# A change to a kernel

A Trainium2 kernel in Tile for eight cores. Each change is traced through the code before it is run; then its result is given, and at the end why.

## The inputs

From the reference program:

~~~python
D_MODEL = 1024
BATCH = 1
SEQ = 1024
DEPTH = 1
HEAD_DIM = 64
A_GROUPS = 12
A_WIDTH = A_GROUPS * HEAD_DIM
A_CHUNK = 128
B_BLOCKS = 12
B_WIDTH = 768
B_BLOCK_DIM = B_WIDTH // B_BLOCKS
B_CONV = 4
RG_C = 8.0
C_HEADS = 12
C_WIDTH = C_HEADS * HEAD_DIM
C_CONFIGS = ((128, 1), (512, 4), (2048, 16))
ATT_BLOCK = 128
N_BUCKETS = 32
MAX_DISTANCE = 2048
N_BRANCH = 3
D_FF = 2816
FFN_CONV = 3
EPS = 1e-6
NEG_INF = -1e30
IN_COLS = 2 * A_WIDTH + 2 * B_WIDTH + 3 * C_WIDTH + N_BRANCH * D_MODEL
kernel_name = "hybrid_gated_parallel_mixers"
_first_inputs = setup_float32
~~~

The reference program's inputs, by name, type and shape, before any split over the cores:

~~~text
x: bfloat16 [1, 1024, 1024]
c: bfloat16 [1, 1024]
w_ada: bfloat16 [1, 1024, 6144]
b_ada: bfloat16 [1, 6144]
norm1: bfloat16 [1, 1024]
w_in: bfloat16 [1, 1024, 8448]
a_ln: bfloat16 [1, 768]
a_ws: bfloat16 [1, 12, 128, 128]
a_bs: bfloat16 [1, 12, 128]
b_conv_w: bfloat16 [1, 4, 768]
b_conv_b: bfloat16 [1, 768]
b_wa: bfloat16 [1, 12, 64, 64]
b_ba: bfloat16 [1, 768]
b_wx: bfloat16 [1, 12, 64, 64]
b_bx: bfloat16 [1, 768]
b_lam: bfloat16 [1, 768]
rel_table: bfloat16 [32, 12]
p_a: bfloat16 [1, 768, 1024]
p_b: bfloat16 [1, 768, 1024]
p_c: bfloat16 [1, 768, 1024]
w_out: bfloat16 [1, 1024, 1024]
norm2: bfloat16 [1, 1024]
f_wgate: bfloat16 [1, 1024, 2816]
f_wup: bfloat16 [1, 1024, 2816]
f_conv_w: bfloat16 [1, 3, 2816]
f_conv_b: bfloat16 [1, 2816]
f_wdown: bfloat16 [1, 2816, 1024]
final_norm: bfloat16 [1024]
~~~

## The kernel

This version passes the check below.

~~~python
import math
import numpy as np
import ml_dtypes
import concourse.bass as bass
from concourse import mybir
BF = mybir.dt.bfloat16
F32 = mybir.dt.float32
AF = mybir.ActivationFunctionType
OP = mybir.AluOpType
C8 = ("core_a", "core_b", "hbm")
GROUPS = [list(range(8))]
EPS = 1e-6
U_LEN = 1152
def input_shard_spec():
    return {
        "x": (None, C8, None),
        "f_wgate": (None, None, C8),
        "f_wup": (None, None, C8),
        "f_conv_w": (None, None, C8),
        "f_conv_b": (None, C8),
    }
def _bucket(dist):
    max_exact = 16
    d = np.maximum(dist, 1).astype(np.float32)
    large = max_exact + (np.log(d / max_exact) / np.log(2048 / max_exact) * 16).astype(np.int32)
    large = np.minimum(large, 31)
    return np.where(dist < max_exact, dist, large).astype(np.int32)
def _consts():
    bf = ml_dtypes.bfloat16
    y = np.arange(U_LEN)
    d = 1023 - y
    c = ((d >= 0) & (d <= 128)).astype(int) + ((d >= 0) & (d <= 512) & (d % 4 == 0)) + ((d >= 0) & (d % 16 == 0))
    b = _bucket(np.maximum(d, 0))
    oh = np.zeros((128, U_LEN), np.float32)
    ok = c > 0
    oh[b[ok], y[ok]] = 1.0
    lc = np.where(ok, np.log(np.maximum(c, 1)), 0.0).astype(np.float32)
    hi = lc.astype(bf).astype(np.float32)
    mid = (lc - hi).astype(bf).astype(np.float32)
    lo = (lc - hi - mid).astype(bf).astype(np.float32)
    oh[32], oh[33], oh[34] = hi, mid, lo
    oh[35] = np.where(ok, 0.0, -1e30)
    ident = np.eye(128, dtype=np.float32)
    tri = np.triu(np.ones((128, 128), np.float32))
    ind = np.zeros((128, 768), np.float32)
    for g in range(12):
        ind[g, g * 64:(g + 1) * 64] = 1.0
    ones = np.ones((128, 128), np.float32)
    main = np.concatenate([ident, tri, ones, ident[::-1]], axis=1).astype(bf)
    side = np.concatenate([oh, ind], axis=1)[:36].astype(bf)
    return main, side
def kernel(tc, ins, outs):
    nc = tc.nc
    main_c, side_c = _consts()
    main_d = nc.inline_tensor(main_c, name="main_tab")
    side_d = nc.inline_tensor(side_c, name="side_tab")
    u_d = nc.dram_tensor("u_scratch", [2, U_LEN], F32)
    g2_d = nc.dram_tensor("g2_scratch", [1024], F32)
    x = ins["x"]
    out = outs[0]
    w_in = ins["w_in"][0].rearrange("(k p) n -> p k n", p=128)
    w_ada = ins["w_ada"][0].rearrange("(p j) n -> p j n", j=8)
    g = nc.gpsimd
    sy = nc.sync
    def after(dma, on):
        tc.add_manual_dep(dma.ins, on.ins.name, mybir.DependencyInfo(mybir.DependencyClass.Sync, mybir.DependencyReason.DATA), reason="hold back")
        return dma
    def bcast(dst, src, name, **pat):
        with tc.collective(replica_groups=GROUPS, shared_outs=[dst], sems=1, stream=name) as cc:
            (recv,) = cc.sems
            n = cc.remote_dma_broadcast_einops(dst, src, remote_sem=recv, **pat)
            cc.wait_inc(recv, n, acquire=[dst])
            return cc.last_trigger
    def a2a(dst, src, name):
        pat = "R p S f -> S p R f" if len(dst.shape) == 3 else "R p S b f -> S p R b f"
        return bcast(dst, src, name, rearrange=pat)
    def ag(dst, src, name):
        pat = "R p f -> S p R f" if len(dst.shape) == 3 else "R p b f -> S p R b f"
        return bcast(dst, src, name, repeat=pat)
    with tc.sbuf_pool(name="pers", bufs=1) as pers, \
            tc.psum_pool(name="ps_mm", bufs=2) as psm, \
            tc.psum_pool(name="ps_s", bufs=2) as pss, \
            tc.psum_pool(name="ps_t", bufs=2) as pst, \
            tc.manual_schedule(engines={mybir.EngineType.PE, mybir.EngineType.Activation, mybir.EngineType.DVE, mybir.EngineType.SP}):
        def mm_tile(shape=(128, 512), dt=F32):
            return psm.tile(list(shape), dt, name="mm", tag="mm")
        def big_tile(shape, dt=F32):
            return pss.tile(list(shape), dt, name="sps", tag="s")
        def t_tile(shape, dt=F32):
            return pst.tile(list(shape), dt, name="tps", tag="t")
        xo = pers.tile([128, 1024], BF, name="xo")
        sy.dma_start(xo[:], x[0, :, :])
        con = pers.tile([128, 512], BF, name="con")
        sy.dma_start(con[:], main_d[:, :])
        cT = pers.tile([128, 8], BF, name="cT")
        nc.scalar.dma_start(cT[:], ins["c"][:, :].rearrange("o (p j) -> p (o j)", j=8))
        ident, tri, ones, flip = (con[:, i * 128:(i + 1) * 128] for i in range(4))
        vra = pers.tile([32, 128], BF, name="vra")
        vr = pers.tile([32, 128], BF, name="vr")
        nc.vector.memset(vra[:], 0.0)
        nc.vector.memset(vr[:], 0.0)
        nc.scalar.dma_start(vra[0:8, :], ins["norm1"][0].rearrange("(k p) -> k p", p=128))
        pidS = nc.sync.partition_id()
        hpS = pidS % 6
        bs = pers.tile([12, 128], BF, name="bs")
        vr2 = pers.tile([4, 384], BF, name="vr2")
        nc.vector.memset(vr2[:], 0.0)
        ind = pers.tile([12, 768], BF, name="ind")
        g.dma_start(vr2[0:3, 0:352], ins["f_conv_w"][0])
        g.dma_start(vr2[3:4, 0:352], ins["f_conv_b"][:, :])
        g.dma_start(vr[8:16, :], ins["norm2"][0].rearrange("(k p) -> k p", p=128))
        mhalf = pers.tile([128, 8], F32, name="mhalf")
        nc.vector.memset(mhalf[:], -0.5)
        epsc = pers.tile([128, 1], F32, name="epsc")
        nc.vector.memset(epsc[:], EPS)
        vca = pers.tile([128, 32], F32, name="vca")
        vc = pers.tile([128, 32], F32, name="vc")
        vf = pers.tile([128, 3, 4], F32, name="vf")
        adaL = pers.tile([128, 6], F32, name="adaL")
        ada1 = pers.tile([128, 8, 2], F32, name="ada1")
        ada2 = pers.tile([128, 8, 4], F32, name="ada2")
        adaf = ada2[:].rearrange("p r i -> p (r i)")
        G1, SH2, SC2, G2 = (adaf[:, 8 * i:8 * i + 8] for i in range(4))
        SH1, SC1 = (ada1[:].rearrange("p r i -> p (r i)")[:, 8 * i:8 * i + 8] for i in range(2))
        s1 = pers.tile([128, 8], F32, name="s1")
        s2 = pers.tile([128, 8], F32, name="s2")
        g1h = pers.tile([128, 8], F32, name="g1h")
        sp4 = pers.tile([128, 2], F32, name="sp4")
        hb = pers.tile([128, 2], F32, name="hb")
        xTo = pers.tile([128, 8, 128], F32, name="xTo")
        identf = pers.tile([128, 128], F32, name="identf")
        wsT = pers.tile([128, 12, 128], BF, name="wsT")
        BB = pers.tile([128, 2, 1024], F32, name="BB", tag="BB")
        relx = pers.tile([36, 2], BF, name="relx")
        wab = pers.tile([128, 2, 128], BF, name="wab")
        aln = pers.tile([128, 768], BF, name="aln")
        fnb = pers.tile([128, 1024], BF, name="fnb")
        qz = pers.tile([128, 2, 1024], BF, name="qz", tag="QZ")
        wp = pers.tile([128, 3, 6, 1024], BF, name="wp", tag="A")
        wo = pers.tile([128, 8, 1024], BF, name="wo", tag="WO")
        wg = pers.tile([128, 8, 352], BF, name="wg")
        wu = pers.tile([128, 8, 352], BF, name="wu")
        adst = pers.tile([128, 8, 192], BF, name="adst")
        gdst = pers.tile([128, 8, 3, 128], BF, name="gdst")
        gflat = gdst[:].rearrange("p r j t -> p (r j) t")
        bdst = pers.tile([128, 8, 128], BF, name="bdst")
        cdst = pers.tile([128, 8, 128], BF, name="cdst")
        tr = pers.tile([128, 2, 1024], F32, name="tr", tag="TM")
        vln = pers.tile([128, 768], BF, name="vln")
        oa = pers.tile([128, 768], BF, name="oa")
        oT = pers.tile([128, 2, 6, 128], BF, name="oT")
        st6 = pers.tile([128, 2, 6], F32, name="st6")
        mv = pers.tile([128, 2], F32, name="mv")
        ra = pers.tile([128, 1], F32, name="ra")
        x0 = pers.tile([128, 1], F32, name="x0")
        nc.vector.memset(relx[:], 1.0)
        nc.vector.memset(wab[:], 0.0)
        nc.vector.memset(qz[64:128, 0, :], 0.0)
        nc.vector.memset(qz[0:64, 1, :], 0.0)
        with tc.sbuf_pool(name="ph1", bufs=1) as ph1:
            xnT = ph1.tile([128, 8, 1024], BF, name="xnT")
            wB = [ph1.tile([128, 8, 128], BF, name=f"wB{j}", tag=f"wB{j}") for j in range(4)]
            wT = ph1.tile([128, 8, 320], BF, name="wT")
            wG = ph1.tile([128, 8, 384], BF, name="wG")
            wsn = ph1.tile([128, 12, 128], BF, name="wsn")
            cond = ph1.tile([128, 8], BF, name="cond")
            with tc.sbuf_pool(name="ph0", bufs=1) as ph0:
                wada = ph0.tile([128, 8, 256], BF, name="wada")
                sy.dma_start(wada[:], w_ada[:, :, bass.ds(pidS * 256, 256)])
                xA = [ph0.tile([128, 8, 4, 128], BF, name=f"xA{i}") for i in range(2)]
                def load_b(j):
                    return sy.dma_start(wB[j][:], w_in[:, :, bass.ds(hpS * 128 + 1536 + 768 * j, 128)])
                sy.dma_start(vra[8:10, :], ins["b_ada"][:, bass.ds(pidS * 256, 256)].rearrange("o (s c) -> (o s) c", c=128))
                load_b(0)
                sy.dma_start(vr[22:26, :], ins["b_conv_w"][0, :, bass.ds(hpS * 128, 128)])
                for i, nm in enumerate(("b_conv_b", "b_ba", "b_bx", "b_lam")):
                    sy.dma_start(vr[26 + i:27 + i, :], ins[nm][:, bass.ds(hpS * 128, 128)])
                sy.dma_start(vr[18:22, :], ins["b_ada"][:, bass.ds(pidS * 512 + 2048, 512)].rearrange("o (s c) -> (o s) c", c=128))
                sy.dma_start(relx[0:32, :], ins["rel_table"][:, bass.ds(hpS * 2, 2)])
                for w, nm in enumerate(("b_wa", "b_wx")):
                    for j in range(2):
                        sy.dma_start(wab[64 * j:64 * j + 64, w, 64 * j:64 * j + 64],
                                     ins[nm][0, bass.ds(hpS * 2 + j, 1), :, :].rearrange("o i j -> i (o j)"))
                nc.scalar.preload_act_table_set("natural_log_exp_and_others")
                junk = ph0.tile([128, 1024], BF, name="junk")
                ssq = ph0.tile([128, 4], F32, name="ssq")
                nc.scalar.activation(junk[:, 0:512], xo[:, 0:512], AF.Square, accum_out=ssq[:, 0:1])
                nc.vector.scalar_tensor_tensor(junk[:, 512:], xo[:, 512:], 1.0, xo[:, 512:], op0=OP.mult, op1=OP.mult, accum_out=ssq[:, 1:2])
                nc.vector.tensor_tensor(ssq[:, 2:3], ssq[:, 0:1], ssq[:, 1:2], op=OP.add)
                nc.scalar.activation(ssq[:, 3:4], ssq[:, 2:3], AF.Ln, bias=epsc[:], scale=1.0 / 1024)
                nc.scalar.activation(ssq[:, 3:4], ssq[:, 3:4], AF.Exp, scale=-0.5)
                th = ph0.tile([128, 8], F32, name="th")
                nc.vector.tensor_scalar(th[:], cT[:], -80.0, None, op0=OP.max)
                nc.scalar.activation(th[:], th[:], AF.Exp, scale=-1.0)
                xs = ph0.tile([128, 1024], BF, name="xs")
                nc.vector.tensor_scalar(xs[:], xo[:], ssq[:, 3:4], None, op0=OP.mult)
                nc.vector.tensor_scalar(th[:], th[:], 1.0, None, op0=OP.add)
                nc.vector.reciprocal(th[:], th[:])
                nc.vector.tensor_tensor(cond[:], cT[:], th[:], op=OP.mult)
                xT = ph0.tile([128, 8, 128], BF, name="xT")
                tps = t_tile((128, 8, 128), BF)
                trig = []
                for hf in range(2):
                    sl = slice(4 * hf, 4 * hf + 4)
                    for k in range(4 * hf, 4 * hf + 4):
                        nc.tensor.transpose(tps[:, k, :], xs[:, k * 128:(k + 1) * 128], ident)
                    if hf == 0:
                        nc.vector.tensor_copy(xT[:, sl, :], tps[:, sl, :])
                    else:
                        nc.scalar.activation(xT[:, sl, :], tps[:, sl, :], AF.Copy)
                    trig.append(ag(xA[hf][:], xT[:, sl, :], f"X{hf}"))
                    if hf == 0:
                        vps = mm_tile((128, 32), BF)
                        nc.tensor.transpose(vps[:], vra[:], ident[0:32, 0:32])
                        nc.vector.tensor_copy(vca[:], vps[:])
                        aps = mm_tile((128, 8))
                        for s in range(2):
                            for j in range(8):
                                nc.tensor.matmul(aps[:, s:s + 1], lhsT=wada[:, j, s * 128:(s + 1) * 128], rhs=cond[:, j:j + 1], start=j == 0, stop=j == 7)
                        nc.vector.tensor_tensor(adaL[:, 0:2], aps[:, 0:2], vca[:, 8:10], op=OP.add)
                        ag(ada1[:], adaL[:, 0:2], "ada1")
                ps = big_tile((128, 1024), BF)
                for k in range(8):
                    nc.tensor.transpose(ps[:, k * 128:(k + 1) * 128], xo[:, k * 128:(k + 1) * 128], ident)
                nc.scalar.activation(xTo[:].rearrange("p k t -> p (k t)"), ps[:], AF.Copy)
                nc.vector.scalar_tensor_tensor(s1[:], SC1, 1.0, vca[:, 0:8], op0=OP.add, op1=OP.mult)
                last = trig[1]
                side = ph0.tile([36, U_LEN], BF, name="side")
                after(load_b(2), last)
                after(sy.dma_start(side[:], side_d[:, 0:U_LEN]), last)
                after(load_b(3), last)
                after(load_b(1), last)
                for i, col in enumerate((pidS * 96, pidS * 96 + 768)):
                    after(sy.dma_start(wT[:, :, 96 * i:96 * i + 96], w_in[:, :, bass.ds(col, 96)]), last)
                after(sy.dma_start(wT[:, :, 192:320], w_in[:, :, bass.ds(hpS * 128 + 4608, 128)]), last)
                def wpart(b, hf):
                    nm = ("p_a", "p_b", "p_c")[b]
                    return lambda: sy.dma_start(wp[:, b, 3 * hf:3 * hf + 3], ins[nm][0].rearrange("(k p) n -> p k n", p=128)[:, 3 * hf:3 * hf + 3])
                def wopart(hf):
                    return lambda: sy.dma_start(wo[:, 4 * hf:4 * hf + 4], ins["w_out"][0].rearrange("(k p) n -> p k n", p=128)[:, 4 * hf:4 * hf + 4])
                wada2 = []
                def load_ada2():
                    for j in range(4):
                        wada2.append(ph1.tile([128, 2, 512], BF, name=f"wadb{j}", tag=f"wB{j}"))
                        d = sy.dma_start(wada2[j][:], w_ada[:, 2 * j:2 * j + 2, bass.ds(pidS * 512 + 2048, 512)])
                    return d
                after(sy.dma_start(bs[:], ins["a_bs"][0]), last)
                after(sy.dma_start(ind[:], side_d[0:12, U_LEN:]), last)
                loads = [
                    lambda: sy.dma_start(wG[:], w_in[:, :, bass.ds(pidS * 384 + 5376, 384)]),
                    lambda: sy.dma_start(wsn[:], ins["a_ws"][0].rearrange("g t s -> t g s")),
                    load_ada2,
                    lambda: sy.dma_start(aln[:], ins["a_ln"][0:1, :].broadcast_to([128, 768])),
                ] + [wpart(b, hf) for b in range(3) for hf in range(2)] + [wopart(0), wopart(1)] + [
                    lambda: sy.dma_start(wg[:], ins["f_wgate"][0].rearrange("(k p) n -> p k n", p=128)),
                    lambda: sy.dma_start(wu[:], ins["f_wup"][0].rearrange("(k p) n -> p k n", p=128)),
                    lambda: sy.dma_start(fnb[:], ins["final_norm"][:].unsqueeze(0).broadcast_to([128, 1024])),
                ]
                def more(inst, n=1):
                    for _ in range(n):
                        if loads:
                            after(loads.pop(0)(), inst)
                def modulate(k):
                    src = xA[k // 4][:, :, k % 4, :]
                    dst = xnT[:, k, :].rearrange("p (r t) -> p r t", t=128)
                    if k % 4 == 2:
                        nc.scalar.activation(dst, src, AF.Identity, bias=SH1[:, k:k + 1], scale=s1[:, k:k + 1])
                    else:
                        nc.vector.tensor_scalar(dst, src, s1[:, k:k + 1], SH1[:, k:k + 1], op0=OP.mult, op1=OP.add)
                mx = ph1
                def proj(w, n):
                    ps = mm_tile()
                    for k in range(8):
                        nc.tensor.matmul(ps[:], lhsT=w[:, k, :], rhs=xnT[:, k, n * 512:(n + 1) * 512], start=k == 0, stop=k == 7)
                    return ps
                xp = mx.tile([128, 3 + 1024], BF, name="xp")
                nc.vector.memset(xp[:, 0:3], 0.0)
                bps = [mm_tile() for n in range(2)]
                for hf in range(2):
                    for k in range(4 * hf, 4 * hf + 4):
                        modulate(k)
                    for n in range(2):
                        for k in range(4 * hf, 4 * hf + 4):
                            nc.tensor.matmul(bps[n][:], lhsT=wB[0][:, k, :], rhs=xnT[:, k, n * 512:(n + 1) * 512], start=k == 0, stop=k == 7)
                vps = t_tile((128, 32), BF)
                nc.tensor.transpose(vps[:], vr[:], ident[0:32, 0:32])
                nc.vector.tensor_copy(vc[:], vps[:])
                ps = t_tile((128, 12), BF)
                for t in range(3):
                    nc.tensor.transpose(ps[:, 4 * t:4 * t + 4], vr2[:, t * 128:(t + 1) * 128], ident[0:4, 0:4])
                nc.vector.tensor_copy(vf[:].rearrange("p t j -> p (t j)"), ps[:])
                nc.vector.tensor_copy(identf[:], ident)
                lm = ph0.tile([128, 4], F32, name="lm")
                nc.vector.tensor_scalar(lm[:, 0:1], vc[:, 29:30], -1.0, 0.0, op0=OP.mult, op1=OP.max)
                nc.vector.scalar_tensor_tensor(lm[:, 1:2], lm[:, 0:1], 2.0, vc[:, 29:30], op0=OP.mult, op1=OP.add)
                nc.scalar.activation(lm[:, 2:3], lm[:, 1:2], AF.Exp, scale=-1.0)
                nc.scalar.activation(lm[:, 3:4], lm[:, 2:3], AF.Ln, bias=1.0)
                nc.vector.tensor_tensor(lm[:, 0:1], lm[:, 0:1], lm[:, 3:4], op=OP.add)
                nc.vector.tensor_scalar(sp4[:, 0:1], lm[:, 0:1], 4.0, None, op0=OP.mult)
                nc.vector.tensor_scalar(sp4[:, 1:2], lm[:, 0:1], -4.0, None, op0=OP.mult)
                nc.vector.tensor_scalar(hb[:], vc[:, 27:29], 0.5, None, op0=OP.mult)
                nc.scalar.preload_act_table_set("exp_and_others")
                for n in range(2):
                    nc.scalar.activation(xp[:, 3 + n * 512:3 + (n + 1) * 512], bps[n][:], AF.Copy)
                us = ph0.tile([2, U_LEN], F32, name="us")
                for n in range(3):
                    ups = t_tile((2, 384))
                    nc.tensor.matmul(ups[:], lhsT=relx[:], rhs=side[:, n * 384:(n + 1) * 384], start=True, stop=True)
                    nc.vector.tensor_scalar(us[:, n * 384:(n + 1) * 384], ups[:], -1.0, None, op0=OP.mult)
                g.dma_start(u_d[:, :], us[:])
                for h in range(2):
                    g.dma_start(BB[:, h, :], bass.AP(u_d, h * U_LEN, [[1, 128], [1, 1024]]))
            with tc.sbuf_pool(name="mix", bufs=1, reuse_waits="tile") as mx:
                xb = mx.tile([128, 1024], BF, name="xb")
                c1 = mx.tile([128, 1024], F32, name="c1")
                av = mx.tile([128, 1024], F32, name="av")
                c2, xi = tr[:, 0, :], tr[:, 1, :]
                kT = mx.tile([128, 1024], BF, name="kT")
                gb = mx.tile([128, 1024], BF, name="gb")
                asrc = mx.tile([128, 8, 192], BF, name="asrc")
                vv = mx.tile([128, 8, 2, 65], BF, name="vv")
                bsrc = mx.tile([128, 8, 128], BF, name="bsrc")
                csrc = mx.tile([128, 8, 128], BF, name="csrc")
                gsrc = mx.tile([128, 8, 3, 128], BF, name="gsrc")
                nc.vector.memset(vv[:, :, :, 64:65], 1.0)
                nc.vector.tensor_scalar(c1[:], xp[:, 3:1027], vc[:, 25:26], vc[:, 26:27], op0=OP.mult, op1=OP.add)
                nc.vector.scalar_tensor_tensor(c1[:], xp[:, 2:1026], vc[:, 24:25], c1[:], op0=OP.mult, op1=OP.add)
                for n in range(2):
                    ps = proj(wB[2], n)
                    sl = slice(n * 512, (n + 1) * 512)
                    for h in range(2):
                        r_ = slice(64 * h, 64 * h + 64)
                        dst = qz[r_, h, sl].rearrange("p (b t) -> p b t", t=128)[:, :, ::-1]
                        src = ps[r_, :].rearrange("p (b t) -> p b t", t=128)
                        nc.scalar.activation(dst, src, AF.Copy, scale=-0.125)
                nc.vector.scalar_tensor_tensor(c1[:], xp[:, 1:1025], vc[:, 23:24], c1[:], op0=OP.mult, op1=OP.add)
                nc.vector.scalar_tensor_tensor(xb[:], xp[:, 0:1024], vc[:, 22:23], c1[:], op0=OP.mult, op1=OP.add)
                for n in range(2):
                    ps = proj(wB[3], n)
                    i_ = nc.scalar.activation(kT[:, n * 512:(n + 1) * 512], ps[:], AF.Copy)
                    more(i_)
                for w in range(2):
                    for n in range(2):
                        ps = t_tile((128, 512))
                        nc.tensor.matmul(ps[:], lhsT=wab[:, w, :], rhs=xb[:, n * 512:(n + 1) * 512], start=True, stop=True)
                        nc.scalar.activation(tr[:, w, n * 512:(n + 1) * 512], ps[:], AF.Tanh, bias=hb[:, w:w + 1], scale=0.5)
                def gate(b, n, chunk):
                    ps = mm_tile()
                    for k in range(8):
                        nc.tensor.matmul(ps[:], lhsT=wG[:, k, b * 128:(b + 1) * 128], rhs=xnT[:, k, n * 512:(n + 1) * 512], start=k == 0, stop=k == 7)
                        if chunk and k % 2 == 1 and k < 7:
                            yield .53
                    more(nc.scalar.activation(gsrc[:, 4 * n:4 * n + 4, b, :], ps[:].rearrange("p (s t) -> p s t", t=128), AF.Tanh, scale=0.5))
                    yield .53
                nc.scalar.activation(av[:], tr[:, 0, :], AF.Exp, bias=sp4[:, 1:2], scale=sp4[:, 1:2])
                nc.scalar.activation(c2, tr[:, 0, :], AF.Tanh, bias=sp4[:, 0:1], scale=sp4[:, 0:1])
                nc.vector.scalar_tensor_tensor(xi, tr[:, 1, :], 1.0, xb[:], op0=OP.add, op1=OP.mult)
                nc.vector.tensor_tensor(c1[:], av[:], av[:], op=OP.mult)
                nc.vector.scalar_tensor_tensor(c1[:], c1[:], 1.0, c2, op0=OP.add, op1=OP.mult)
                for n in range(2):
                    list(gate(0, n, False))
                nc.scalar.activation(c1[:], c1[:], AF.Sqrt)
                nc.vector.tensor_copy(x0[:], xi[:, 0:1])
                nc.vector.scalar_tensor_tensor(xi, c1[:], 0.5, xi, op0=OP.mult, op1=OP.mult)
                nc.vector.tensor_scalar(xi[:, 0:1], x0[:], 0.5, None, op0=OP.mult)
                nc.vector.tensor_tensor_scan(c1[:], av[:], xi, 0.0, op0=OP.mult, op1=OP.add)
                for n in range(2):
                    ps = proj(wB[1], n)
                    i_ = nc.scalar.activation(gb[:, n * 512:(n + 1) * 512], ps[:], AF.Gelu_apprx_tanh)
                    more(i_)
                nc.vector.tensor_tensor(bsrc[:].rearrange("p s t -> p (s t)"), c1[:], gb[:], op=OP.mult)
                a2a(bdst[:], bsrc[:], "B")
                for t in range(8):
                    ps = mm_tile((128, 320))
                    for k in range(8):
                        nc.tensor.matmul(ps[:], lhsT=xnT[:, k, t * 128:(t + 1) * 128], rhs=wT[:, k, :], start=k == 0, stop=k == 7)
                    i_ = nc.scalar.activation(asrc[:, t, :], ps[:, 0:192], AF.Gelu_apprx_tanh)
                    nc.scalar.activation(vv[:, t, :, 0:64], ps[:, 192:320].rearrange("p (h e) -> p h e", h=2), AF.Copy)
                    if t in (0, 3, 6):
                        more(i_)
                a2a(adst[:], asrc[:], "A")
                SP_, PB, PT, ST, OPS = {}, {}, {}, {}, {}
                at = tc.sbuf_pool(name="att", bufs=2)
                with at as at:
                    def S(qb):
                        w = (qb + 1) * 128
                        for h in range(2):
                            sps = SP_[h] = big_tile((128, 1024))
                            for n in range(0, w, 512):
                                e = min(n + 512, w)
                                nc.tensor.matmul(sps[:, n:e], lhsT=qz[:, h, qb * 128:(qb + 1) * 128], rhs=kT[:, n:e], start=True, stop=True)
                    SBT = {}
                    def TT(qb, h):
                        w = (qb + 1) * 128
                        if h == 0:
                            ST[qb] = at.tile([128, 4], F32, name="st")
                        sb = SBT[h] = at.tile([128, 1024], F32, name="sb")
                        nc.vector.tensor_tensor_reduce(sb[:, 0:w], SP_[h][:, 0:w], BB[:, h, 896 - qb * 128:1024], 1.0, 3e38, OP.add, OP.min, ST[qb][:, h:h + 1])
                    def E(qb, h):
                        w = (qb + 1) * 128
                        pb = PB[h] = at.tile([128, 1024], BF, name=f"pb{h}", bufs=1)
                        return nc.scalar.activation(pb[:, 0:w], SBT[h][:, 0:w], AF.Exp, bias=ST[qb][:, h:h + 1], scale=-1.0)
                    def T(qb, h):
                        w = (qb + 1) * 128
                        tps = t_tile((128, 1024), BF)
                        for kb in range(qb + 1):
                            nc.tensor.transpose(tps[:, kb * 128:(kb + 1) * 128], PB[h][:, kb * 128:(kb + 1) * 128], ident)
                        pt = PT[h] = at.tile([128, 1024], BF, name=f"pt{h}", bufs=1)
                        if h == 0:
                            nc.scalar.activation(pt[:, 0:w], tps[:, 0:w], AF.Copy)
                        else:
                            nc.vector.tensor_copy(pt[:, 0:w], tps[:, 0:w])
                    def PV(qb):
                        ops = t_tile((128, 2, 65))
                        for h in range(2):
                            for kb in range(qb + 1):
                                nc.tensor.matmul(ops[:, h, :], lhsT=PT[h][:, kb * 128:(kb + 1) * 128], rhs=vv[:, kb, h, :], start=kb == 0, stop=kb == qb)
                        nc.vector.reciprocal(ST[qb][:, 2:4], ops[:, :, 64])
                        nc.vector.tensor_tensor(csrc[:, qb, :].rearrange("p (h e) -> p h e", h=2), ops[:, :, 0:64],
                                                ST[qb][:, 2:4].unsqueeze(2).broadcast_to([128, 2, 64]), op=OP.mult)
                    tm2 = []
                    def filler():
                        for n in range(2):
                            yield from gate(1, n, True)
                        for i in range(2):
                            nc.vector.bn_stats(st6[:, i, :], adst[:, 4 * i:4 * i + 4, 96:192])
                        nc.vector.bn_aggr(mv[:], st6[:].rearrange("p a b -> p (a b)"))
                        nc.vector.tensor_scalar(ra[:], mv[:, 1:2], EPS, None, op0=OP.add)
                        g.tensor_tensor(ra[:], ra[:], mhalf[:, 0:1], op=OP.pow)
                        nc.vector.tensor_scalar(vln[:].rearrange("p (r c) -> p r c", c=96), adst[:, :, 96:192], mv[:, 0:1], ra[:], op0=OP.subtract, op1=OP.mult)
                        nc.vector.tensor_tensor(vln[:], vln[:], aln[:], op=OP.mult)
                        for n in range(2):
                            yield from gate(2, n, True)
                        a2a(gdst[:], gsrc[:], "G")
                        for q in range(2):
                            ps = mm_tile((128, 768), BF)
                            for i in range(6):
                                nc.tensor.transpose(ps[:, i * 128:(i + 1) * 128], wsn[:, q * 6 + i, :], ident)
                            nc.vector.tensor_tensor(wsT[:, q * 6:q * 6 + 6, :], ps[:].rearrange("p (g t) -> p g t", t=128),
                                                    tri.unsqueeze(1).broadcast_to([128, 6, 128]), op=OP.mult)
                            yield .4
                        aps2 = mm_tile((128, 8))
                        for s in range(4):
                            for j in range(8):
                                nc.tensor.matmul(aps2[:, s:s + 1], lhsT=wada2[j // 2][:, j % 2, s * 128:(s + 1) * 128], rhs=cond[:, j:j + 1], start=j == 0, stop=j == 7)
                        nc.vector.tensor_tensor(adaL[:, 2:6], aps2[:, 0:4], vc[:, 18:22], op=OP.add)
                        ag(ada2[:], adaL[:, 2:6], "ada2")
                        g.dma_start(g2_d[:].rearrange("(k p) -> p k", p=128), G2)
                        yield .8
                        for i in range(2):
                            ps = mm_tile((128, 384))
                            nc.tensor.matmul(ps[:], lhsT=bs[:], rhs=ind[:, i * 384:(i + 1) * 384], start=True, stop=False)
                            for gg in range(6):
                                gi = i * 6 + gg
                                nc.tensor.matmul(ps[:, gg * 64:(gg + 1) * 64], lhsT=wsT[:, gi, :], rhs=vln[:, gi * 64:(gi + 1) * 64], start=False, stop=gg == 5)
                            nc.vector.tensor_tensor(oa[:, i * 384:(i + 1) * 384].rearrange("p (r c) -> p r c", c=96), ps[:].rearrange("p (r c) -> p r c", c=96), adst[:, 4 * i:4 * i + 4, 0:96], op=OP.mult)
                            yield .5
                        to_channels(0, lambda j: oa[:, j * 128:(j + 1) * 128], ident)
                        yield .5
                        mgt = pers.tile([128, 2, 8, 128], F32, name="mgt", tag="TM")
                        tm2.append(mgt)
                        for b in range(2):
                            src = oT[:, 0] if b == 0 else bdst[:]
                            for c in range(4):
                                sl = slice(2 * c, 2 * c + 2)
                                ps = mm_tile((128, 2, 128))
                                for m in range(2):
                                    for k in range(6):
                                        nc.tensor.matmul(ps[:, m, :], lhsT=wp[:, b, k, (2 * c + m) * 128:(2 * c + m + 1) * 128], rhs=src[:, k, :], start=k == 0, stop=k == 5)
                                nc.vector.scalar_tensor_tensor(mgt[:, b, sl, :], gflat[:, 8 * b + 2 * c:8 * b + 2 * c + 2, :], 1.0, ps[:], op0=OP.add, op1=OP.mult)
                                if b > 0:
                                    g.tensor_tensor(mgt[:, 0, sl, :], mgt[:, 0, sl, :], mgt[:, 1, sl, :], op=OP.add)
                                yield .8
                    def to_channels(i, src, perm):
                        ps = mm_tile((128, 768), BF)
                        for j in range(6):
                            nc.tensor.transpose(ps[:, j * 128:(j + 1) * 128], src(j), perm)
                        nc.vector.tensor_copy(oT[:, i].rearrange("p k t -> p (k t)"), ps[:])
                        return oT[:, i]
                    fl = filler()
                    def fill(us):
                        while us > 0:
                            c = next(fl, None)
                            if c is None:
                                return
                            us -= c
                    order = [7, 6, 5, 4, 0, 3, 1, 2]
                    S(7)
                    TT(7, 0)
                    TT(7, 1)
                    fill(1.0)
                    E(7, 0)
                    E(7, 1)
                    quota = [2.6, 2.6, 2.4, 2.2, 1.6, 1.6, 1.6, 1.6]
                    for i, qb in enumerate(order):
                        nx = order[i + 1] if i < 7 else None
                        if nx is not None:
                            S(nx)
                            TT(nx, 0)
                        fill(quota[i] * .5)
                        T(qb, 0)
                        T(qb, 1)
                        if nx is not None:
                            TT(nx, 1)
                            E(nx, 0)
                        fill(quota[i] * .25)
                        if nx is not None:
                            E(nx, 1)
                        fill(quota[i] * .25)
                        PV(qb)
                    a2a(cdst[:], csrc[:], "C")
                    fill(99)
                    mgt = tm2[0]
                    while loads:
                        more(last)
        with tc.sbuf_pool(name="ph2", bufs=1, reuse_waits="tile") as p2:
            mg = mgt[:, 0]
            tm = mgt[:, 1]
            mgb = p2.tile([128, 8, 128], BF, name="mgb")
            nc.vector.tensor_scalar(g1h[:], G1, 0.5, None, op0=OP.mult)
            nc.vector.scalar_tensor_tensor(s2[:], SC2, 1.0, vc[:, 8:16], op0=OP.add, op1=OP.mult)
            src = to_channels(1, lambda j: cdst[:, j, :], flip)
            def ctile(c):
                return (mm_tile if c % 2 == 0 else t_tile)((128, 2, 128))
            for c in range(4):
                ps = ctile(c)
                sl = slice(2 * c, 2 * c + 2)
                for m in range(2):
                    for k in range(6):
                        nc.tensor.matmul(ps[:, m, :], lhsT=wp[:, 2, k, (2 * c + m) * 128:(2 * c + m + 1) * 128], rhs=src[:, k, :], start=k == 0, stop=k == 5)
                nc.vector.scalar_tensor_tensor(tm[:, sl, :], gflat[:, 16 + 2 * c:18 + 2 * c, :], 1.0, ps[:], op0=OP.add, op1=OP.mult)
                nc.vector.tensor_tensor(mgb[:, sl, :], mg[:, sl, :], tm[:, sl, :], op=OP.add)
            x1s = pers.tile([128, 2, 1024], F32, name="x1s", tag="BB")
            x1T = x1s[:, 0].rearrange("p (k t) -> p k t", t=128)
            sq = p2.tile([128, 8, 128], BF, name="sq")
            warm = p2.tile([128, 2], F32, name="warm")
            nc.scalar.activation(warm[:, 0:1], g1h[:, 0:1], AF.Abs)
            nc.scalar.activation(warm[:, 1:2], warm[:, 0:1], AF.Sqrt)
            for c in range(4):
                ps = ctile(c)
                for m in range(2):
                    mm = 2 * c + m
                    for k in range(8):
                        nc.tensor.matmul(ps[:, m, :], lhsT=wo[:, k, mm * 128:(mm + 1) * 128], rhs=mgb[:, k, :], start=k == 0, stop=k == 7)
                for m in range(2):
                    mm = 2 * c + m
                    nc.vector.scalar_tensor_tensor(x1T[:, mm, :], ps[:, m, :], g1h[:, mm:mm + 1], xTo[:, mm, :], op0=OP.mult, op1=OP.add)
                nc.scalar.activation(sq[:, 2 * c:2 * c + 2, :], x1T[:, 2 * c:2 * c + 2, :], AF.Square)
            ps = mm_tile((128, 128))
            for k in range(8):
                nc.tensor.matmul(ps[:], lhsT=ones, rhs=sq[:, k, :], start=k == 0, stop=k == 7)
            r2 = p2.tile([128, 128], F32, name="r2")
            nc.scalar.activation(r2[:], ps[:], AF.Sqrt, bias=epsc[:], scale=1.0 / 1024)
            nc.vector.reciprocal(r2[:], r2[:])
            nc.scalar.activation(warm[:, 0:1], warm[:, 1:2], AF.Gelu_apprx_tanh)
            xn2s = p2.tile([128, 8, 128], BF, name="xn2s")
            xn2 = [pers.tile([128, 8, 4, 128], BF, name="xn2a", tag="WO"), p2.tile([128, 8, 4, 128], BF, name="xn2b")]
            g2b = pers.tile([128, 1024], F32, name="g2b", tag="QZ")
            g.dma_start(g2b[:], g2_d[:].unsqueeze(0).broadcast_to([128, 1024]))
            x1 = x1s[:, 1]
            for hf in range(2):
                ps = t_tile((128, 512))
                for m in range(4):
                    nc.tensor.transpose(ps[:, m * 128:(m + 1) * 128], x1T[:, hf * 4 + m, :], identf[:])
                nc.scalar.activation(x1[:, hf * 512:(hf + 1) * 512], ps[:], AF.Copy)
            for hf in range(2):
                sl = slice(4 * hf, 4 * hf + 4)
                nc.vector.tensor_tensor(tm[:, sl, :], x1T[:, sl, :], r2[:].unsqueeze(1).broadcast_to([128, 4, 128]), op=OP.mult)
                for k in range(4 * hf, 4 * hf + 4):
                    if k % 2 == 0:
                        nc.scalar.activation(xn2s[:, k, :], tm[:, k, :], AF.Identity, bias=SH2[:, k:k + 1], scale=s2[:, k:k + 1])
                    else:
                        nc.vector.tensor_scalar(xn2s[:, k, :], tm[:, k, :], s2[:, k:k + 1], SH2[:, k:k + 1], op0=OP.mult, op1=OP.add)
                trx = ag(xn2[hf][:], xn2s[:, sl, :], f"Y{hf}")
            wd = p2.tile([128, 3, 8, 1024], BF, name="wd")
            wdr = ins["f_wdown"][0].rearrange("(r c) n -> c r n", r=8)
            for t, pw in enumerate((128, 128, 96)):
                for q in range(2):
                    after(sy.dma_start(wd[0:pw, t, 4 * q:4 * q + 4], wdr[t * 128:t * 128 + pw, 4 * q:4 * q + 4]), trx)
            with tc.sbuf_pool(name="ffn", bufs=2) as fp:
                hdst = []
                for t, pw in enumerate((128, 128, 96)):
                    gp = fp.tile([128, 2 + 1024], BF, name="gp")
                    hs = p2.tile([128, 8, 128], BF, name=f"hs{t}")
                    hd = p2.tile([128, 8, 128], BF, name=f"hd{t}")
                    hdst.append(hd)
                    if pw < 128:
                        nc.gpsimd.memset(hs[96:128], 0.0)
                    nc.vector.memset(gp[:, 0:2], 0.0)
                    for n in range(2):
                        sl = slice(n * 512, (n + 1) * 512)
                        pgu = [mm_tile(), big_tile((128, 512))]
                        for wi, wt in enumerate((wg, wu)):
                            for k in range(8):
                                nc.tensor.matmul(pgu[wi][0:pw, :], lhsT=wt[:, k, t * 128:t * 128 + pw], rhs=xn2[k // 4][:, 4 * n:4 * n + 4, k % 4, :], start=k == 0, stop=k == 7)
                            if wi == 0:
                                nc.scalar.activation(gp[0:pw, 2 + n * 512:2 + (n + 1) * 512], pgu[0][0:pw, :], AF.Copy)
                        cv = fp.tile([128, 512], F32, name="cv")
                        ge = fp.tile([128, 512], BF, name="ge")
                        nc.vector.tensor_scalar(cv[0:pw, :], gp[0:pw, 2 + n * 512:514 + n * 512], vf[0:pw, t, 2:3], None, op0=OP.mult)
                        nc.vector.scalar_tensor_tensor(cv[0:pw, :], gp[0:pw, 1 + n * 512:513 + n * 512], vf[0:pw, t, 1:2], cv[0:pw, :], op0=OP.mult, op1=OP.add)
                        nc.vector.scalar_tensor_tensor(cv[0:pw, :], gp[0:pw, n * 512:512 + n * 512], vf[0:pw, t, 0:1], cv[0:pw, :], op0=OP.mult, op1=OP.add)
                        nc.scalar.activation(ge[0:pw, :], cv[0:pw, :], AF.Gelu_apprx_tanh, bias=vf[0:pw, t, 3:4])
                        nc.vector.tensor_tensor(hs[0:pw, 4 * n:4 * n + 4, :].rearrange("p s t -> p (s t)"), ge[0:pw, :], pgu[1][0:pw, :], op=OP.mult)
                    a2a(hd[:], hs[:], f"H{t}")
                yps = [t_tile((128, 512)) for n in range(2)]
                for t, pw in enumerate((128, 128, 96)):
                    for n in range(2):
                        for r in range(8):
                            nc.tensor.matmul(yps[n][:], lhsT=hdst[t][0:pw, r, :], rhs=wd[0:pw, t, r, n * 512:(n + 1) * 512], start=t == 0 and r == 0, stop=t == 2 and r == 7)
                x2 = tm[:].rearrange("p k t -> p (k t)")
                sqj = mg[:, 0:4, :].rearrange("p k t -> p (k t)")
                sf = p2.tile([128, 4], F32, name="sf")
                for n in range(2):
                    sl = slice(n * 512, (n + 1) * 512)
                    nc.vector.tensor_tensor(x2[:, sl], yps[n][:], g2b[:, sl], op=OP.mult)
                    nc.vector.tensor_tensor(x2[:, sl], x2[:, sl], x1[:, sl], op=OP.add)
                    nc.scalar.activation(sqj, x2[:, sl], AF.Square, accum_out=sf[:, n:n + 1])
                nc.vector.tensor_scalar(sf[:, 2:3], sf[:, 0:1], sf[:, 1:2], 1.0 / 1024, op0=OP.add, op1=OP.mult)
                nc.vector.tensor_scalar(sf[:, 2:3], sf[:, 2:3], EPS, None, op0=OP.add)
                g.tensor_tensor(sf[:, 3:4], sf[:, 2:3], mhalf[:, 0:1], op=OP.pow)
                yo = p2.tile([128, 1024], BF, name="yo")
                fin = pers.tile([128, 8, 1024], BF, name="fin", tag="A")
                for n in range(2):
                    sl = slice(n * 512, (n + 1) * 512)
                    nc.vector.scalar_tensor_tensor(yo[:, sl], x2[:, sl], sf[:, 3:4], fnb[:, sl], op0=OP.mult, op1=OP.mult)
                ag(fin[:], yo[:], "F")
                sy.dma_start(out=out[0].rearrange("(r p) d -> p r d", p=128), in_=fin[:])
~~~

## The check

Each version is built for the chip and then run in the instruction-level simulator with its race detector on. The run must end, and the outputs must be finite and agree with the reference within bounds. A version can fail by a data race, a semaphore race, a deadlock, NaN or inf, wrong values, a read of memory that it has not written, or a refusal by the build. The simulator fills memory that was never written with NaN and refuses most reads of bytes that still belong to an earlier tile. Tile gives a tile its slot at its first write; tiles of one tag take their slots in the order in which the code first writes them, while other ready work may be reordered; a deadlock over slots is found when the kernel is built. The race detector takes semaphore waits and drains, with what follows from them, as order. Queue order serves between TensorE's matmuls and transposes, except in the row-tile case below; on another engine it does not order a compute instruction's write after an earlier compute instruction's read, whatever the distance. It also counts as data races, when nothing orders them, two engines on one PSUM bank and 32-partition quadrant, reads included; two matmuls from different row tiles of one tiling mode into one bank and quadrant; and two Pool instructions in which different Q7 cores both read or both write the same 16 partitions, the cores being counted from each operand's start partition. A wait on an engine's compute instruction covers its earlier compute instructions. Most reads of SBUF or PSUM bytes last written under another tensor's name are refused, padding included.

## Change 1, to the kernel above

~~~diff
--- before.py
+++ after.py
@@ -225,8 +225,8 @@
                 nc.scalar.activation(xTo[:].rearrange("p k t -> p (k t)"), ps[:], AF.Copy)
                 nc.vector.scalar_tensor_tensor(s1[:], SC1, 1.0, vca[:, 0:8], op0=OP.add, op1=OP.mult)
                 last = trig[1]
-                side = ph0.tile([36, U_LEN], BF, name="side")
-                after(load_b(2), last)
+                side = ph1.tile([36, U_LEN], BF, name="side")
+                after(load_b(2), trig[0])
                 after(sy.dma_start(side[:], side_d[:, 0:U_LEN]), last)
                 after(load_b(3), last)
                 after(load_b(1), last)
@@ -267,6 +267,7 @@
                         nc.scalar.activation(dst, src, AF.Identity, bias=SH1[:, k:k + 1], scale=s1[:, k:k + 1])
                     else:
                         nc.vector.tensor_scalar(dst, src, s1[:, k:k + 1], SH1[:, k:k + 1], op0=OP.mult, op1=OP.add)
+                us = ph1.tile([2, U_LEN], F32, name="us")
                 mx = ph1
                 def proj(w, n):
                     ps = mm_tile()
@@ -277,19 +278,22 @@
                 nc.vector.memset(xp[:, 0:3], 0.0)
                 bps = [mm_tile() for n in range(2)]
                 for hf in range(2):
+                    if hf == 1:
+                        vps = t_tile((128, 32), BF)
+                        nc.tensor.transpose(vps[:], vr[:], ident[0:32, 0:32])
+                        nc.vector.tensor_copy(vc[:], vps[:])
+                        ps = t_tile((128, 12), BF)
+                        for t in range(3):
+                            nc.tensor.transpose(ps[:, 4 * t:4 * t + 4], vr2[:, t * 128:(t + 1) * 128], ident[0:4, 0:4])
+                        nc.vector.tensor_copy(vf[:].rearrange("p t j -> p (t j)"), ps[:])
+                        nc.vector.tensor_copy(identf[:], ident)
                     for k in range(4 * hf, 4 * hf + 4):
                         modulate(k)
                     for n in range(2):
                         for k in range(4 * hf, 4 * hf + 4):
                             nc.tensor.matmul(bps[n][:], lhsT=wB[0][:, k, :], rhs=xnT[:, k, n * 512:(n + 1) * 512], start=k == 0, stop=k == 7)
-                vps = t_tile((128, 32), BF)
-                nc.tensor.transpose(vps[:], vr[:], ident[0:32, 0:32])
-                nc.vector.tensor_copy(vc[:], vps[:])
-                ps = t_tile((128, 12), BF)
-                for t in range(3):
-                    nc.tensor.transpose(ps[:, 4 * t:4 * t + 4], vr2[:, t * 128:(t + 1) * 128], ident[0:4, 0:4])
-                nc.vector.tensor_copy(vf[:].rearrange("p t j -> p (t j)"), ps[:])
-                nc.vector.tensor_copy(identf[:], ident)
+                for n in range(2):
+                    nc.scalar.activation(xp[:, 3 + n * 512:3 + (n + 1) * 512], bps[n][:], AF.Copy)
                 lm = ph0.tile([128, 4], F32, name="lm")
                 nc.vector.tensor_scalar(lm[:, 0:1], vc[:, 29:30], -1.0, 0.0, op0=OP.mult, op1=OP.max)
                 nc.vector.scalar_tensor_tensor(lm[:, 1:2], lm[:, 0:1], 2.0, vc[:, 29:30], op0=OP.mult, op1=OP.add)
@@ -300,16 +304,6 @@
                 nc.vector.tensor_scalar(sp4[:, 1:2], lm[:, 0:1], -4.0, None, op0=OP.mult)
                 nc.vector.tensor_scalar(hb[:], vc[:, 27:29], 0.5, None, op0=OP.mult)
                 nc.scalar.preload_act_table_set("exp_and_others")
-                for n in range(2):
-                    nc.scalar.activation(xp[:, 3 + n * 512:3 + (n + 1) * 512], bps[n][:], AF.Copy)
-                us = ph0.tile([2, U_LEN], F32, name="us")
-                for n in range(3):
-                    ups = t_tile((2, 384))
-                    nc.tensor.matmul(ups[:], lhsT=relx[:], rhs=side[:, n * 384:(n + 1) * 384], start=True, stop=True)
-                    nc.vector.tensor_scalar(us[:, n * 384:(n + 1) * 384], ups[:], -1.0, None, op0=OP.mult)
-                g.dma_start(u_d[:, :], us[:])
-                for h in range(2):
-                    g.dma_start(BB[:, h, :], bass.AP(u_d, h * U_LEN, [[1, 128], [1, 1024]]))
             with tc.sbuf_pool(name="mix", bufs=1, reuse_waits="tile") as mx:
                 xb = mx.tile([128, 1024], BF, name="xb")
                 c1 = mx.tile([128, 1024], F32, name="c1")
@@ -325,6 +319,8 @@
                 nc.vector.memset(vv[:, :, :, 64:65], 1.0)
                 nc.vector.tensor_scalar(c1[:], xp[:, 3:1027], vc[:, 25:26], vc[:, 26:27], op0=OP.mult, op1=OP.add)
                 nc.vector.scalar_tensor_tensor(c1[:], xp[:, 2:1026], vc[:, 24:25], c1[:], op0=OP.mult, op1=OP.add)
+                nc.vector.scalar_tensor_tensor(c1[:], xp[:, 1:1025], vc[:, 23:24], c1[:], op0=OP.mult, op1=OP.add)
+                nc.vector.scalar_tensor_tensor(xb[:], xp[:, 0:1024], vc[:, 22:23], c1[:], op0=OP.mult, op1=OP.add)
                 for n in range(2):
                     ps = proj(wB[2], n)
                     sl = slice(n * 512, (n + 1) * 512)
@@ -333,17 +329,28 @@
                         dst = qz[r_, h, sl].rearrange("p (b t) -> p b t", t=128)[:, :, ::-1]
                         src = ps[r_, :].rearrange("p (b t) -> p b t", t=128)
                         nc.scalar.activation(dst, src, AF.Copy, scale=-0.125)
-                nc.vector.scalar_tensor_tensor(c1[:], xp[:, 1:1025], vc[:, 23:24], c1[:], op0=OP.mult, op1=OP.add)
-                nc.vector.scalar_tensor_tensor(xb[:], xp[:, 0:1024], vc[:, 22:23], c1[:], op0=OP.mult, op1=OP.add)
-                for n in range(2):
-                    ps = proj(wB[3], n)
-                    i_ = nc.scalar.activation(kT[:, n * 512:(n + 1) * 512], ps[:], AF.Copy)
-                    more(i_)
                 for w in range(2):
                     for n in range(2):
                         ps = t_tile((128, 512))
                         nc.tensor.matmul(ps[:], lhsT=wab[:, w, :], rhs=xb[:, n * 512:(n + 1) * 512], start=True, stop=True)
                         nc.scalar.activation(tr[:, w, n * 512:(n + 1) * 512], ps[:], AF.Tanh, bias=hb[:, w:w + 1], scale=0.5)
+                nc.scalar.activation(av[:], tr[:, 0, :], AF.Exp, bias=sp4[:, 1:2], scale=sp4[:, 1:2])
+                nc.scalar.activation(c2, tr[:, 0, :], AF.Tanh, bias=sp4[:, 0:1], scale=sp4[:, 0:1])
+                nc.scalar.preload_act_table_set("sqrt_and_others")
+                nc.vector.scalar_tensor_tensor(xi, tr[:, 1, :], 1.0, xb[:], op0=OP.add, op1=OP.mult)
+                nc.vector.tensor_tensor(c1[:], av[:], av[:], op=OP.mult)
+                nc.vector.scalar_tensor_tensor(c1[:], c1[:], 1.0, c2, op0=OP.add, op1=OP.mult)
+                for n in range(2):
+                    ps = proj(wB[3], n)
+                    i_ = nc.scalar.activation(kT[:, n * 512:(n + 1) * 512], ps[:], AF.Copy)
+                    more(i_)
+                for n in range(3):
+                    ups = t_tile((2, 384))
+                    nc.tensor.matmul(ups[:], lhsT=relx[:], rhs=side[:, n * 384:(n + 1) * 384], start=True, stop=True)
+                    nc.vector.tensor_scalar(us[:, n * 384:(n + 1) * 384], ups[:], -1.0, None, op0=OP.mult)
+                g.dma_start(u_d[:, :], us[:])
+                for h in range(2):
+                    g.dma_start(BB[:, h, :], bass.AP(u_d, h * U_LEN, [[1, 128], [1, 1024]]))
                 def gate(b, n, chunk):
                     ps = mm_tile()
                     for k in range(8):
@@ -352,14 +359,9 @@
                             yield .53
                     more(nc.scalar.activation(gsrc[:, 4 * n:4 * n + 4, b, :], ps[:].rearrange("p (s t) -> p s t", t=128), AF.Tanh, scale=0.5))
                     yield .53
-                nc.scalar.activation(av[:], tr[:, 0, :], AF.Exp, bias=sp4[:, 1:2], scale=sp4[:, 1:2])
-                nc.scalar.activation(c2, tr[:, 0, :], AF.Tanh, bias=sp4[:, 0:1], scale=sp4[:, 0:1])
-                nc.vector.scalar_tensor_tensor(xi, tr[:, 1, :], 1.0, xb[:], op0=OP.add, op1=OP.mult)
-                nc.vector.tensor_tensor(c1[:], av[:], av[:], op=OP.mult)
-                nc.vector.scalar_tensor_tensor(c1[:], c1[:], 1.0, c2, op0=OP.add, op1=OP.mult)
-                for n in range(2):
-                    list(gate(0, n, False))
                 nc.scalar.activation(c1[:], c1[:], AF.Sqrt)
+                nc.scalar.preload_act_table_set("gelu_apprx_tanh_and_others")
+                list(gate(0, 0, False))
                 nc.vector.tensor_copy(x0[:], xi[:, 0:1])
                 nc.vector.scalar_tensor_tensor(xi, c1[:], 0.5, xi, op0=OP.mult, op1=OP.mult)
                 nc.vector.tensor_scalar(xi[:, 0:1], x0[:], 0.5, None, op0=OP.mult)
@@ -420,6 +422,7 @@
                                                 ST[qb][:, 2:4].unsqueeze(2).broadcast_to([128, 2, 64]), op=OP.mult)
                     tm2 = []
                     def filler():
+                        yield from gate(0, 1, True)
                         for n in range(2):
                             yield from gate(1, n, True)
                         for i in range(2):
@@ -491,17 +494,17 @@
                     fill(1.0)
                     E(7, 0)
                     E(7, 1)
-                    quota = [2.6, 2.6, 2.4, 2.2, 1.6, 1.6, 1.6, 1.6]
+                    quota = [2.6, 2.6, 2.4, 2.2, 2.2, 2.2, 2.2, 2.2]
                     for i, qb in enumerate(order):
                         nx = order[i + 1] if i < 7 else None
                         if nx is not None:
                             S(nx)
                             TT(nx, 0)
+                            TT(nx, 1)
                         fill(quota[i] * .5)
                         T(qb, 0)
                         T(qb, 1)
                         if nx is not None:
-                            TT(nx, 1)
                             E(nx, 0)
                         fill(quota[i] * .25)
                         if nx is not None:
~~~

### Trace

1. Hunks in order.
- `side` moves from `ph0` to `ph1`; `load_b(2)` is held behind `trig[0]` instead of `last`.
- `us` moves from `ph0` to `ph1`.
- The `vr` and `vr2` transposes and the `vc`, `vf`, `identf` copies move between the two halves of the `bps` loop (PSUM tag `t`).
- The `xp` copies move ahead of the `lm` chain; the `us` block leaves the `ph0` scope.
- The last two conv taps move ahead of `proj(wB[2])`.
- The tanh, exp and `c1` work moves ahead of `proj(wB[3])`; the `us` and `BB` block follows; two table preloads are added.
- `gate(0, 1)` moves into `filler`; `quota` changes; `TT(nx, 1)` moves ahead of `T(qb, 0)`.

2. `load_b(2)` writes `wB[2]`, first read at `proj(wB[2], n)`. `trig[0]` is the X0 broadcast trigger, which precedes the SP instruction in the code. The DMA needs nothing but its own slot, so an earlier release only lets it start sooner. Closed.

3. Mid-loop transposes: can tag `t` jam on its two slots? The earlier `t` tile is `tps` of `xs`, whose readers are the two `xT` copies, both written before. `vps` takes one slot, the 12-column `ps` the other once `tps` is released. The DVE copies that free them follow at once, and the PE waits only for the DMAs into `vr` and `vr2`. `bps` holds both `mm` slots, and nothing between takes tag `mm`. The `bps` group stays open across these transposes, but they write other PSUM tiles, so they cannot clear its bits. Closed by the `t_tile` calls.

4. `xp` copies now precede `lm`; AF.Copy is in every set by the Trainium skill's ScalarE page, so the active table does not matter. `lm` reads `vc`, copied earlier. Both conv taps read `xp` and `vc`, already written, and `xb` is complete before the `wab` matmuls. Closed.

5. Gate arithmetic: `c1` is written by the taps, then by `av*av`, after `xb` has read it on the DVE, and then by Sqrt. `c2` comes from `tr[:, 0, :]` in place, after `av` has read it; dependencies are tracked by tile accesses. The order of values is as before. Sqrt precedes `gate(0, 0)`, whose Tanh runs after the gelu preload; any set load an activation needs is put in by the build. Closed.

6. `us` block: `relx` [36, 2] and `side` [36, 384] produce `ups` [2, 384], which the DVE negates into `us`. All three slices, 0 to 383, 384 to 767 and 768 to 1151, are written before `g.dma_start(u_d[:, :], us[:])`. The `BB` loads follow in the code and precede `TT(7, 0)`. Three `ups` tiles rotate over two slots, and each is freed by its DVE read. The data path closes.

7. Load list: 4 + 6 + 2 + 3 = 15 entries. Pops: kT two (`wG`, `wsn`), `gate(0, 0)` one (`load_ada2`), gb two (`aln`, first `wp`), asrc three, filler gates five, which makes 13; the final `while loads` takes two. `wG` is queued before its first gate. `load_ada2` waits on the last reads of the `wB` tiles, and `proj(wB[1])` needs no later SP load. All six `wp` parts are queued by pop 10, ahead of their use in filler and in `ph2`. `a2a(gdst)` still follows all six gates: (0,0), then (0,1), then (1,n) and (2,n). Closed.

8. `TT(nx, 1)` earlier: tag `sb` has two slots. At i = 0, `TT(6, 0)` and `TT(6, 1)` reuse the slots of `TT(7, ·)`, whose readers `E(7, 0)` and `E(7, 1)` were issued before the loop. In a middle trip E(nx,1) ends its own trip's softmax, in the code before the next S. The last trip has no `nx`. `pb0` is rewritten by `E(nx, 0)` after `T(qb, 0)`. No cycle.

9. Space: does the longer life of `side` and `us` fit? `side` is 1152 × 2 = 2304 B and `us` 1152 × 4 = 4608 B per partition. In `ph0` that room came back for `mix`; in `ph1` it stays live through `att`. Added up:
- `pers`, large tiles: xo 2048, con 1024, vra and vr 512, bs 256, vr2 768, ind 1536, xTo 4096, identf 512, wsT 3072, BB 8192, wab 512, aln 1536, fnb 2048, qz 4096, wp 36864, wo 16384, wg and wu 11264, adst 3072, gdst 6144, bdst and cdst 4096, tr 8192, vln and oa 3072, oT 3072: 122368. The small ones (cT, mhalf, epsc, vca, vc, vf, adaL, ada1, ada2, s1, s2, g1h, sp4, hb, relx, st6, mv, ra, x0) add 752: 123120.
- `ph1`: xnT 16384, wB 8192, wT 5120, wG 6144, wsn 3072, cond 16, xp 2054: 40982, now + 6912 = 47894.
- `mix`: xb 2048, c1 4096, av 4096, kT 2048, gb 2048, asrc 3072, vv 2080, bsrc 2048, csrc 2048, gsrc 6144: 29728.
- `att`: st 32, sb 8192, pb0 and pb1 4096, pt0 and pt1 4096: 16416.

10. Before: 123120 + 40982 + 29728 + 16416 = 210246 B. After: 217158 B. The Trainium skill's SBUF page gives 224 KiB per partition less 16 KiB of DMA-descriptor scratch, about 208 KiB, or 212992 B. The old total lies 2746 B under; the new one 4166 B over, and alignment padding only adds.

11. Is that limit the one in force? A second peak tests it: `ph2` (mgb, sq, xn2s and yo 8192, warm 8, r2 512, xn2b 8192, wd 49152, hs and hd 12288, sf 16 = 78360) with `ffn` (gp 4104, cv 4096, ge 2048 = 10248) and `pers` gives 211728 B, also just under 212992. Both passing peaks fit 208 KiB, so the passing code does not contradict it; the exact figure the builder uses is not printed.

12. Could `att` or `mix` take back room from `ph1`? `ph1` encloses both, its tags are distinct with one slot each, and `xnT`, `wG`, `wsn` and `wadb` are read inside filler. Nothing printed returns the `side` or `us` slots to another pool.

13. Weighing: order, slots and values close in every moved block. The remaining fault is the space total inside `att`, met at build time before any instruction runs and independent of schedule. The forecast is that the build will refuse the kernel for lack of SBUF, with doubt only over the builder's exact limit.

Verdict before the run: the build refuses it (chance of passing: 21 in 100).

### Result

The version was refused by the build.

~~~text
ValueError: Not enough space for pool "att" with 16.0625 kb per partition, max_allocated=0 in MemoryType.SB. There was 11.53125 kb per partition left
Pool allocated at kernel.py:440
~~~

## Trying a fix

Steps 9 and 10 found this: "att" needs 16.0625 kb, 16448 B, and 11.53125 kb, 11808 B, were left, 4640 B short. `side` and `us` in `ph1` took 6912 B. Tags `WO` and `A`, idle until `wo` and `wp` load, can hold both; `side` alone exceeds the 2272 B spare.

~~~diff
--- before.py
+++ after.py
@@ -137,4 +137,6 @@
         fnb = pers.tile([128, 1024], BF, name="fnb")
         qz = pers.tile([128, 2, 1024], BF, name="qz", tag="QZ")
+        us = pers.tile([2, U_LEN], F32, name="us", tag="A")
+        side = pers.tile([36, U_LEN], BF, name="side", tag="WO")
         wp = pers.tile([128, 3, 6, 1024], BF, name="wp", tag="A")
         wo = pers.tile([128, 8, 1024], BF, name="wo", tag="WO")
@@ -226,5 +228,4 @@
                 nc.vector.scalar_tensor_tensor(s1[:], SC1, 1.0, vca[:, 0:8], op0=OP.add, op1=OP.mult)
                 last = trig[1]
-                side = ph1.tile([36, U_LEN], BF, name="side")
                 after(load_b(2), trig[0])
                 after(sy.dma_start(side[:], side_d[:, 0:U_LEN]), last)
@@ -268,5 +269,4 @@
                     else:
                         nc.vector.tensor_scalar(dst, src, s1[:, k:k + 1], SH1[:, k:k + 1], op0=OP.mult, op1=OP.add)
-                us = ph1.tile([2, U_LEN], F32, name="us")
                 mx = ph1
                 def proj(w, n):
~~~

`ph1` shrinks by 6912 B, so 18720 B remain for the 16448 B of `att`; `pers` does not grow, since 36864 B and 16384 B slots already exist. The first `wp` load must now wait for the `u_d` store that reads `us`, and the first `wo` load for the `ups` matmuls. Neither earlier user needs a later SP load, so no cycle forms. The risk left is a fault in the moved blocks that the early refusal hid. Chance of passing: 84 in 100.

The patched version passed the check.

The run confirms that the tiles now fit, and that sharing `WO` and `A` brings no deadlock or race in the check; the patched version was not run on a chip. The patch cures the fault and keeps every reordering of the change; only `side` and `us` lie in `pers` slots instead of `ph1`. It gives up some freedom: the first `wp` load waits for the `u_d` store, the first `wo` load for the `ups` matmuls. Another place for `us`, not tried here, would be the slot of `gsrc`, 6144 B, with `side` left in `WO`.

## Why change 1 failed

Pools open at the same time add up against one limit per partition, and a nested pool gets only what the pools around it leave. In the original kernel `side` and `us` lay in `ph0`, which closes before `mix` and `att` open, so their bytes came back for those pools. `ph1` stays open around both.

On a chip. The build refuses this version, so no program exists and nothing reaches a chip.

The trace in hindsight. The forecast was right, by the right cause; steps 9 and 10 decided it, with step 12 ruling out that `mix` or `att` takes the bytes back. Step 9's "`att`: st 32" counts raw bytes: each `st` is padded to 32 B, so the two take 64 B and the pool 16448 B, not 16416. Step 10's "2746 B under" and "4166 B over" are each 474 B too favourable: by the message the figures are 2272 B spare before and 4640 B short after. Padding each tile to 32 B accounts for 314 B of that (240 in `pers`, 42 in `ph1`, 32 in `att`); nothing printed accounts for the other 160 B. Step 11's 211728 B is a raw sum too: padding adds 336 B, and the peak still lies under 212992 B. Its open doubt about the builder's exact limit is settled as far as needed: `att` does not fit. The moves that steps 2 to 8 follow were not run in the refused version; they passed in the patched version, where `side` and `us` lie in other slots.

To carry over. When a tile moves from a pool that closes early to one that stays open, add its bytes, padded, to the total at every pool opened later inside that longer life. A tile that shares the existing slot of a tag, and is no larger than it, adds nothing. Here the innermost pool, `att`, was the one that no longer fitted.
